# A change to a kernel

A Trainium2 kernel in Tile for eight cores. Each change is traced through the code before it is run; then its result is given, and at the end why.

## The inputs

From the reference program:

~~~python
D_MODEL = 1024
BATCH = 1
SEQ = 512
DEPTH = 1
GRID_W = 64
CTX_LEN = 256
N_HEADS = 8
N_KV_HEADS = 2
HEAD_DIM = 128
ROPE_THETA = 10000.0
Q_BLOCK = 128
CONV_DIM = 512
CONV_WIDTH = 31
FFN_DIM = 2816
FFN_CONV_WIDTH = 3
EPS = 1e-6
Q_DIM = N_HEADS * HEAD_DIM
KV_DIM = N_KV_HEADS * HEAD_DIM
IN_DIM = Q_DIM + 2 * KV_DIM + 2 * CONV_DIM + 2 * D_MODEL
SPLITS = (Q_DIM, Q_DIM + KV_DIM, Q_DIM + 2 * KV_DIM, Q_DIM + 2 * KV_DIM + 2 * CONV_DIM)
kernel_name = 'hybrid_gqa_conformer_convglu_dit_block'
_drawn_inputs = setup_float32
def setup_float32(seed: int = 0) -> dict:
    key = jax.random.key(0)
    ks = jax.random.split(key, 24)
    def nrm(k, shape, scale):
        return jax.random.normal(k, shape, jnp.float32) * scale
    return {
        'x': nrm(ks[0], (BATCH, SEQ, D_MODEL), 1.0),
        'c': nrm(ks[1], (BATCH, D_MODEL), 1.0),
        'ctx': nrm(ks[2], (BATCH, CTX_LEN, D_MODEL), 1.0),
        'c_ctx': nrm(ks[3], (D_MODEL,), 1.0),
        'w_mod': nrm(ks[4], (DEPTH, D_MODEL, 6 * D_MODEL), 0.5 * D_MODEL ** -0.5),
        'b_mod': nrm(ks[5], (DEPTH, 6 * D_MODEL), 0.02),
        'norm1_g': 1.0 + nrm(ks[6], (DEPTH, D_MODEL), 0.02),
        'w_in': nrm(ks[7], (DEPTH, D_MODEL, IN_DIM), D_MODEL ** -0.5),
        'q_norm_g': 1.0 + nrm(ks[8], (DEPTH, HEAD_DIM), 0.02),
        'k_norm_g': 1.0 + nrm(ks[9], (DEPTH, HEAD_DIM), 0.02),
        'w_attn_out': nrm(ks[10], (DEPTH, Q_DIM, D_MODEL), Q_DIM ** -0.5),
        'conv_dw_w': nrm(ks[11], (DEPTH, CONV_WIDTH, CONV_DIM), CONV_WIDTH ** -0.5),
        'conv_dw_b': nrm(ks[12], (DEPTH, CONV_DIM), 0.02),
        'conv_ln_g': 1.0 + nrm(ks[13], (DEPTH, CONV_DIM), 0.02),
        'conv_ln_b': nrm(ks[14], (DEPTH, CONV_DIM), 0.02),
        'w_conv_out': nrm(ks[15], (DEPTH, CONV_DIM, D_MODEL), CONV_DIM ** -0.5),
        'w_out': nrm(ks[16], (DEPTH, D_MODEL, D_MODEL), D_MODEL ** -0.5),
        'norm2_g': 1.0 + nrm(ks[17], (DEPTH, D_MODEL), 0.02),
        'w_up': nrm(ks[18], (DEPTH, D_MODEL, 2 * FFN_DIM), D_MODEL ** -0.5),
        'ffn_dw_w': nrm(ks[19], (DEPTH, FFN_CONV_WIDTH, FFN_DIM), FFN_CONV_WIDTH ** -0.5),
        'ffn_dw_b': nrm(ks[20], (DEPTH, FFN_DIM), 0.02),
        'w_down': nrm(ks[21], (DEPTH, FFN_DIM, D_MODEL), FFN_DIM ** -0.5),
        'final_g': 1.0 + nrm(ks[22], (D_MODEL,), 0.02),
    }
def setup_float32(seed=0):
    import zlib
    import numpy as np
    out = dict(_drawn_inputs(seed))
    spreads = {}
    factors = {'ctx': 8.0,
     'c_ctx': 3.155,
     'b_mod': 2.851,
     'norm1_g': 8.0,
     'q_norm_g': 8.0,
     'k_norm_g': 8.0,
     'conv_dw_b': 22.758,
     'conv_ln_g': 34.018,
     'conv_ln_b': 35.22,
     'norm2_g': 8.0,
     'ffn_dw_b': 23.725,
     'final_g': 8.132}
    for name, (base, spread) in spreads.items():
        noise = np.random.default_rng([zlib.crc32(name.encode()), seed]).standard_normal(out[name].shape)
        drawn = base * np.exp(spread * noise) if base else spread * noise
        out[name] = __import__('jax').numpy.asarray(drawn.astype(out[name].dtype))
    for name, factor in factors.items():
        out[name] = (out[name] * factor).astype(out[name].dtype)
    return out
def setup_inputs():
    return {k: jnp.asarray(v).astype(jnp.bfloat16) for k, v in setup_float32(0).items()}
~~~

## The kernel

This version passes the check below. Parts that the changes do not touch are left out, as marked.

~~~python
from contextlib import ExitStack
import ml_dtypes
import numpy as np
import concourse.bass as bass
from concourse import mybir
F32 = mybir.dt.float32
BF = mybir.dt.bfloat16
H16 = mybir.dt.float16
ACT = mybir.ActivationFunctionType
ALU = mybir.AluOpType
AX = mybir.AxisListType
EPS = 1e-6
GROUPS = [list(range(8))]
ALL = ("core_a", "core_b", "hbm")
def input_shard_spec():
    return {
        "x": (None, ALL, None),
        "ctx": (None, ALL, None),
        "c": (None, ALL),
        "c_ctx": (ALL,),
        "w_mod": (None, ALL, None),
        "conv_dw_w": (None, None, ALL),
# ... lines 23 to 26 left out
    }
def rope_tables():
    inv = 10000.0 ** (-np.arange(0, 64, 2, dtype=np.float64) / 64)
    t = np.arange(512)
    ang = np.concatenate([(t // 64)[:, None] * inv, (t % 64)[:, None] * inv], axis=1)
    ang = np.repeat(ang, 2, axis=1).T
    return np.cos(ang), np.sin(ang)
def kernel(tc, ins, outs):
    nc = tc.nc
    sp, act, dve, pool, pe = nc.sync, nc.scalar, nc.vector, nc.gpsimd, nc.tensor
# ... lines 37 to 49 left out
    c16 = nc.inline_tensor(np.concatenate([perm, eye, cos, sin], 1).astype(np.float16), name="c16")
# ... lines 51 to 53 left out
    pid = sp.partition_id()
    SC = 128.0 ** -0.5
    NC = [128, 128, 96]
    def bc(ap, axis, shape):
        return ap.unsqueeze(axis).broadcast_to(shape)
    with tc.sbuf_pool(name="sb", bufs=1) as sb:
        TAGS = {}
# ... lines 61 to 70 left out
        def T(shape, dt, name):
            if name in TAGS:
                return sb.tile(shape, dt, name=name, tag=TAGS[name][0], bufs=TAGS[name][1])
            return sb.tile(shape, dt, name=name)
        cur = [None, None]
        def P(shape, name, dt=F32, tag=None):
            tag = tag or cur[1][0]
            return cur[0].tile(shape, dt, name=name, tag=tag, bufs=dict(cur[1][1])[tag])
        w_in, w_mod = ins["w_in"][0], ins["w_mod"][0]
        xc = T([96, 1024], BF, "xc")
        cc2 = T([128, 2], BF, "cc2")
        wm = T([128, 6144], BF, "wm")
        prm = T([128, 256], H16, "prm")
        csq = T([128, 2, 512], H16, "csq")
        CBF = T([128, 448], BF, "CBF")
        csk = T([128, 2, 64], H16, "csk")
        wkv = T([128, 2, 8, 256], BF, "wkv")
        wq = T([128, 8, 128], BF, "wq")
        wug = T([128, 8, 384], BF, "wug")
        wao = T([128, 8, 1024], BF, "wao")
        wco = T([128, 4, 1024], BF, "wco")
        wo = T([128, 8, 1024], BF, "wo")
        wua = T([128, 8, 352], BF, "wua")
        wub = T([128, 8, 352], BF, "wub")
        fgb = T([128, 256], BF, "fgb")
        va = T([48, 128], BF, "va")
        va2 = T([18, 128], BF, "va2")
        wrm = T([128, 512], BF, "wrm")
        vb = T([64, 128], BF, "vb")
        vb2 = T([64, 128], BF, "vb2")
        ones = T([128, 128], BF, "ones")
# ... lines 102 to 107 left out
        sp.dma_start(out=xc[0:64, :], in_=ins["x"][0])
        pool.dma_start(out=CBF[:, 0:128], in_=cbf[:, 0:128])
        sp.dma_start(out=wm[:, 0:1024], in_=w_mod[:, 0:1024])
        sp.dma_start(out=wm[:, 1024:2048], in_=w_mod[:, 1024:2048])
        sp.dma_start(out=xc[64:96, :], in_=ins["ctx"][0])
# ... lines 113 to 115 left out
        pool.dma_start(out=va2[16:17, :], in_=ins["k_norm_g"][:, :])
        pool.dma_start(out=va2[17:18, :], in_=ins["q_norm_g"][:, :])
        def wslice(c0, n):
            return w_in[:, bass.ds(pid * n + c0, n)].rearrange("(k p) n -> p k n", p=128)
        w_kv = w_in[:, 1024:1536].rearrange("(k p) (v n) -> p v k n", p=128, v=2)
        for k in range(0, 8, 4):
            sp.dma_start(out=wkv[:, 0, k:k + 4, :], in_=w_kv[:, 0, k:k + 4, :])
        sp.dma_start(out=prm[:], in_=c16[:, 0:256])
        sp.dma_start(out=csk[:], in_=c16[:, 256:1280].rearrange("p (w t) -> p w t", w=2)[:, :, bass.ds(pid * 64, 64)])
        identb, id2h = CBF[:, 0:128], CBF[:, 128:192]
# ... lines 126 to 130 left out
        epsb = T([128, 1], F32, "epsb")
# ... lines 132 to 141 left out
        vr = T([128, 6, 128], BF, "vr")
        hr = T([128, 8, 8, 64], H16, "hr")
        cr = T([128, 4, 8 * 8], BF, "cr")
# ... lines 145 to 148 left out
        hm = h2r[:].bitcast(H16).rearrange("p r k t -> p (r k t)").rearrange("p (k t) -> p k t", k=8)
        ro = h2r[:].rearrange("p r k t -> p (r k t)").rearrange("p (w r f) -> p w r f", w=2, r=8)
        Pe = hr[:].rearrange("p r k t -> p (r k t)")[:, 0:3072].rearrange("p (i s) -> p i s", i=4)
        recvs = [mr, mr2, krx, krc, vr, hr, cr, gr, ar, h2r]
        with ExitStack() as stack, tc.manual_schedule(), tc.collective(replica_groups=GROUPS, shared_outs=[t[:] for t in recvs], sems=18) as cc:
            sems = iter(cc.sems)
            def exch(pairs, acq):
                s = next(sems)
                tot = 0
                for o, i, pat, kind in pairs:
                    kw = {kind: pat}
                    if "p j)" in pat:
                        kw["sizes"] = {"p": 16}
                    elif "(p j)" in pat:
                        kw["sizes"] = {"p": 16}
                    elif "(S q)" in pat:
                        kw["sizes"] = {"q": 16}
                    tot += cc.remote_dma_broadcast_einops(o, i, remote_sem=s, **kw)
                cc.wait_inc(s, tot, acquire=acq)
            def rsqrt(out, in_, tmp, scale, parts=128):
                act.activation(tmp, in_, ACT.Ln, bias=epsb[0:parts], scale=scale)
                act.activation(out, tmp, ACT.Exp, scale=-0.5)
            def pools(tags):
                if cur[0] is not None:
                    stack.close()
                cur[0] = stack.enter_context(tc.psum_pool(name="ps%d" % len(used), bufs=1))
                used.append(1)
                cur[1] = (tags[0][0], tags)
            used = []
            pools([("ps", 7), ("W", 1)])
            W = P([128, 512], "W", F32, "W")
            def warm(n, out=None):
                out = W[:] if out is None else out
                for _ in range(n):
                    pe.matmul(out, lhsT=ones[:], rhs=wrm[:, 0:out.shape[-1]], start=True, stop=True, skip_group_check=True)
            warm(15)
            vap = P([128, 48], "vap", BF)
            pe.transpose(vap[:], va[:], identb[0:48, 0:48])
            V = T([128, 48], F32, "V")
            dve.tensor_copy(V[:], vap[:])
# ... lines 189 to 208 left out
            mp = P([128, 16, 2], "mp")
# ... lines 210 to 212 left out
            dve.scalar_tensor_tensor(ms[:].rearrange("p (n v) -> p n v", v=2), bc(V[:, 0:16], 2, [128, 16, 2]), 0.125, mp[:], ALU.mult, ALU.add)
            exch([(mr[:], ms[:], "R p c -> S p R c", "repeat")], [mr[:]])
            dve.memset(wq[0:1, 0, 0:1], 0.0)
            for k in range(0, 8, 4):
                sp.dma_start(out=wq[:, k:k + 4, :], in_=wslice(0, 128)[:, k:k + 4, :])
            sp.dma_start(out=vb[11:42, 0:64], in_=ins["conv_dw_w"][0])
            sp.dma_start(out=vb[10:41, 64:128], in_=ins["conv_dw_w"][0])
            hp = []
            xn = T([128, 8, 64], H16, "xn")
            for q in range(2):
                t = P([128, 4, 96], "hp%d" % q)
# ... lines 224 to 231 left out
            va2p = P([128, 18], "va2p", BF)
            pe.transpose(va2p[:], va2[:], identb[0:18, 0:18])
            V2 = T([128, 18], F32, "V2")
            dve.tensor_copy(V2[:], va2p[:])
            warm(6)
            dve.memset(wkv[0:1, 1, 0, 0:1], 0.0)
            for k in range(0, 8, 4):
                sp.dma_start(out=wkv[:, 1, k:k + 4, :], in_=w_kv[:, 1, k:k + 4, :])
# ... lines 240 to 249 left out
            lnv = lambda n: ins[n][0].rearrange("(P j) -> j P", j=4)
            pool.dma_start(out=vb2[0:4, :], in_=lnv("conv_ln_g"))
            pool.dma_start(out=vb2[4:8, :], in_=lnv("conv_ln_b"))
            pool.dma_start(out=vb2[43:49, :], in_=ins["ffn_dw_w"][0, :, 0:256].rearrange("t (c p) -> c t p", c=2))
            pool.dma_start(out=vb2[49:52, 0:96], in_=ins["ffn_dw_w"][0, :, 256:352])
            pool.dma_start(out=vb2[52:54, :], in_=ins["ffn_dw_b"][0, 0:256].rearrange("(c p) -> c p", c=2))
            pool.dma_start(out=vb2[54:55, 0:96], in_=ins["ffn_dw_b"][:, 256:352])
# ... lines 257 to 261 left out
            def slab(dst, src, k):
                if k % 2 == 0 and dst is wao:
                    sp.dma_start(out=dst[:, k, :], in_=src[128 * k:128 * k + 128, :])
                else:
                    for e in range(2):
                        sp.dma_start(out=dst[:, k, 512 * e:512 * e + 512], in_=src[128 * k:128 * k + 128, 512 * e:512 * e + 512])
            for k in range(8):
                slab(wao, ins["w_attn_out"][0], k)
            for k in range(8):
                slab(wo, ins["w_out"][0], k)
            w_up = ins["w_up"][0]
            for k in range(0, 8, 2):
                for w, c0 in ((wua, 0), (wub, 2816)):
                    src = w_up[:, bass.ds(pid * 352 + c0, 352)].rearrange("(k p) n -> p k n", p=128)
                    sp.dma_start(out=w[:, k:k + 2, :], in_=src[:, k:k + 2, :])
# ... lines 277 to 287 left out
            for q in range(2):
# ... lines 289 to 296 left out
                for k in range(4):
                    act.activation(hT[:, 4 * q + k, 64:96], hp[q][:, k, 64:96], ACT.Identity,
                                   bias=msum[:, 4 * q + k, 1:2], scale=gs[:, 4 * q + k, 1:2])
            def modh(k, on_act=False):
                o, i = hm[:, k, :].rearrange("p (r t) -> p r t", r=8), hr[:, :, k, :]
                if on_act:
                    act.activation(o, i, ACT.Identity, bias=msum[:, k, 0:1], scale=gs[:, k, 0:1])
                else:
                    dve.tensor_scalar(o, i, gs[:, k, 0:1], msum[:, k, 0:1], ALU.mult, ALU.add)
            xtp = P([128, 8, 64], "xtp", BF)
            for k in range(8):
                pe.transpose(xtp[:, k, :], xc[0:64, 128 * k:128 * k + 128], identb[0:64, 0:64])
            kp = P([128, 2, 96], "kp")
# ... lines 310 to 316 left out
            act.copy(kf[:], kp[:])
# ... lines 318 to 324 left out
            vbp = P([128, 64], "vbp", BF)
            pe.transpose(vbp[:], vb[:], identb[0:64, 0:64])
            VB = T([128, 64], F32, "VB")
            act.copy(VB[:, 0:43], vbp[:, 0:43])
            D = T([128, 34, 64], BF, "D")
            ksp = P([128, 2, 96], "ksp")
            pe.matmul(ksp[:], lhsT=ones[:], rhs=ksq[:], start=True, stop=True)
            rop = P([128, 2, 64], "rop")
            pe.matmul(rop[:], lhsT=permk[:], rhs=kf[:, :, 0:64], start=True, stop=True)
            kl = T([128, 2, 96], F32, "kl")
            krs = T([128, 2, 96], F32, "krs")
            rsqrt(krs[:], ksp[:], kl[:], 1.0 / 128)
            act.copy(xT[:], xtp[:])
            act.activation(kg[:], kf[:, :, 64:96], ACT.Identity, scale=V2[:, 16:17])
            qp = P([128, 512], "qp")
            for k in range(8):
                pe.matmul(qp[:], lhsT=wq[:, k, :], rhs=hm[:, k, :], start=k == 0, stop=k == 7)
# ... lines 342 to 345 left out
            dve.tensor_tensor(kt2[:], rop[:], bc(csk[:, 1, :], 1, [128, 2, 64]), ALU.mult)
# ... lines 347 to 353 left out
            pool.tensor_tensor(D[:], bc(id2h, 1, [128, 34, 64]), bc(VB[:, 9:43], 2, [128, 34, 64]), ALU.mult)
            qsq = T([128, 512], BF, "qsq")
# ... lines 356 to 360 left out
            act.copy(qf[:], qp[:])
            dve.tensor_tensor(qsq[:], qf[:], qf[:], ALU.mult)
            vp = P([96, 256], "vp")
            for k in range(8):
                pe.matmul(vp[:], lhsT=hT[:, k, :], rhs=wkv[:, 1, k, :], start=k == 0, stop=k == 7)
            qro = P([128, 512], "qro")
            pe.matmul(qro[:], lhsT=permq[:], rhs=qf[:], start=True, stop=True)
            qsp = P([128, 512], "qsp")
            pe.matmul(qsp[:], lhsT=ones[:], rhs=qsq[:], start=True, stop=True)
            vd = T([96, 8, 128], BF, "vd")
            for h in range(2):
                act.copy(vd[:, 4 * h:4 * h + 4, :], bc(vp[:, 128 * h:128 * h + 128], 1, [96, 4, 128]))
            lnS = T([128, 1], F32, "lnS")
            dve.memset(lnS[:], float(np.log(SC)))
            act.activation(ql[:], qsp[:], ACT.Ln, bias=epsb[:], scale=1.0 / 128)
            act.activation(ql[:], ql[:], ACT.Exp, bias=lnS[:], scale=-0.5)
            dve.scalar_tensor_tensor(qt1[:], qf[:], V2[:, 17:18], csq[:, 0, :], ALU.mult, ALU.mult)
            dve.tensor_tensor(qt2[:], qro[:], csq[:, 1, :], ALU.mult)
            exch([(vr[:, 0:4, :], vd[0:64], "R (p j) S f -> S (R p) j f", "rearrange"),
                  (vr[:, 4:6, :], vd[64:96], "R (p j) S f -> S (R p) j f", "rearrange")], [vr[:]])
            pools([("S", 1), ("TX", 1), ("G0", 1), ("G1", 1), ("FB", 1)])
            up_ = P([128, 512], "up_", F32, "FB")
            bp_, ap_ = up_[:, 0:256], up_[:, 256:512]
            def ugen():
                for dst, c0 in ((bp_, 64), (ap_, 0)):
                    for k in range(8):
                        for e in range(2):
                            pe.matmul(dst[64 * e:64 * e + 64, :], lhsT=wug[:, k, c0:c0 + 64],
                                      rhs=hm[:, k, e::2], start=k == 0, stop=k == 7, skip_group_check=True)
                        yield
            gp = [P([128, 512], "gp0", F32, "G0"), P([128, 512], "gp1", F32, "G1")]
            def gmm():
                for w in range(2):
                    for k in range(8):
                        pe.matmul(gp[w][:], lhsT=wug[:, k, 128 + 128 * w:256 + 128 * w], rhs=hm[:, k, :], start=k == 0, stop=k == 7)
                        yield
            def step(g, n):
                for _ in range(n):
                    next(g, None)
# ... lines 400 to 407 left out
            SS = P([128, 1536], "SS", F32, "S")
            TX = P([128, 1024], "TX", F32, "TX")
            txv = TX[:, 0:768].rearrange("p (j q) -> p j q", j=6)
            ot = TX[:, 768:896]
            spare = TX[:, 896:1024]
            qi = [slice(128 * i, 128 * i + 128) for i in range(4)]
            xo = [0, 256]
            def S_(i):
                o = 768 * (i % 2)
                b = i % 2
                pe.matmul(SS[:, o + xo[b]:o + xo[b] + 512], lhsT=qT[:, qi[i]], rhs=kxf, start=True, stop=True, skip_group_check=True)
                c0 = o + (512 if b == 0 else 0)
                pe.matmul(SS[:, c0:c0 + 256], lhsT=qT[:, qi[i]], rhs=kcf, start=True, stop=True, skip_group_check=True)
            def M_(i):
                sv = SS[:, 768 * (i % 2):768 * (i % 2) + 768]
                dve.tensor_reduce(nm[:, i:i + 1], sv, AX.X, ALU.max, negate=True)
                act.activation(Pe[:, i, :], sv, ACT.Exp, bias=nm[:, i:i + 1], accum_out=sm[:, i:i + 1])
            def R_(i):
                dve.reciprocal(sm[:, i:i + 1], sm[:, i:i + 1])
                dve.tensor_scalar(dg[:, i, :], id16, sm[:, i:i + 1], None, ALU.mult)
            def X_(i):
                b = i % 2
                for j in range(6):
                    c0 = 512 if b == 0 else 0
                    src = Pe[:, i, xo[b] + j:xo[b] + 512:4] if j < 4 else Pe[:, i, c0 + j - 4:c0 + 256:2]
                    pe.matmul(txv[:, j, :], lhsT=src, rhs=dg[:, i, :], start=True, stop=True, skip_group_check=True)
            def C_(i):
                (dve.tensor_copy if i == 3 else act.copy)(pt[:, :, qi[i]], txv)
            def V_(i):
                for j in range(6):
                    pe.matmul(ot, lhsT=vr[:, j, :], rhs=pt[:, j, qi[i]], start=j == 0, stop=j == 5, skip_group_check=True)
                dve.tensor_copy(ao[:, qi[i]], ot)
# ... lines 440 to 442 left out
            dve.tensor_scalar(us[:], bp_, -40.0, None, ALU.max)
            act.activation(ub[:], us[:], ACT.Exp, scale=-1.0)
            act.activation(us[:], ub[:], ACT.Ln, bias=1.0)
            act.activation(ub[:], us[:], ACT.Exp, scale=-1.0)
            dve.tensor_tensor(qt2[:], qt1[:], qt2[:], ALU.add)
            dve.tensor_tensor(qT[:], qt2[:], ql[:], ALU.mult)
# ... lines 449 to 455 left out
            step(gg_, 3)
            cvp = P([128, 256], "cvp", F32, "FB")
            for d in range(17):
                pe.matmul(cvp[:], lhsT=D[:, 2 * d:2 * d + 2, :], rhs=hpad[:, d:d + 256], start=d == 0, stop=d == 16)
                if d == 8:
# ... lines 461 to 464 left out
            act.activation(cv[:, 1::2], cvp[0:64, :], ACT.Identity, bias=VB[0:64, 8:9])
            act.activation(cv[:, 0::2], cvp[64:128, :], ACT.Identity, bias=VB[64:128, 8:9])
            exch([(cr[:], cv[:].rearrange("c (s t) -> c s t", s=8), "R (p j) S t -> S (R p) j t", "rearrange")], [cr[:]])
# ... lines 468 to 471 left out
            X_(1)
            C_(1)
            S_(3)
            step(gg_, 2)
# ... lines 476 to 478 left out
            dve.tensor_copy(VB2[:], vbp2[:])
            VBh = T([128, 8], F32, "VBh")
            pool.tensor_scalar(VBh[:], VB2[:, 0:8], 0.5, None, ALU.mult)
# ... lines 482 to 484 left out
            mnp = P([128, 64], "mnp", F32, "FB")
# ... lines 486 to 495 left out
            step(gg_, 3)
# ... lines 497 to 504 left out
            X_(3)
# ... lines 506 to 513 left out
            step(gg_, 3)
# ... lines 515 to 522 left out
            step(gg_, 16)
            ge = T([128, 2, 512], H16, "ge")
            act.activation(ge[:, 0, :], gp[0][:], ACT.Tanh, scale=0.5)
            act.activation(ge[:, 1, :], gp[1][:], ACT.Tanh, scale=0.5)
# ... lines 527 to 533 left out
            pools([("ps", 6), ("FA", 1), ("FB", 1)])
            H = [slice(0, 4), slice(4, 8)]
# ... lines 536 to 623 left out
            hh = T([128, 3, 512], BF, "hh")
            def upmm(i, e):
                w, c = up[i]
                n = NC[c]
                for k in range(4 * e, 4 * e + 4):
                    pe.matmul(upt[i][0:n, :], lhsT=w[:, k, 128 * c:128 * c + n], rhs=h2r[:, :, k, :], start=k == 0, stop=k == 7)
            def glu(c, gg):
                n = NC[c]
                tok = lambda ap: ap.rearrange("p (s j q) -> p s j q", s=8, j=4)
                if c < 2:
                    dve.tensor_tensor(hh[0:n, c, :].rearrange("p (j s q) -> p s j q", s=8, j=4), tok(upt[2 * c + 1][0:n, :]), tok(gg[0:n, :]), ALU.mult)
                    return
                for j in range(4):
                    dve.tensor_tensor(hh[0:n, c, 128 * j:128 * j + 128].rearrange("p (s q) -> p s q", s=8),
                                      tok(upt[2 * c + 1][0:n, :])[:, :, j, :], tok(gg[0:n, :])[:, :, j, :], ALU.mult)
            def dconv(c):
                a = upt[2 * c]
                w0, w1, w2 = (VB2[:, 43 + 3 * c + t:44 + 3 * c + t] for t in range(3))
                t = T([128, 512], F32, "ct%d" % c)
                act.activation(t[:], a[:], ACT.Identity, bias=VB2[:, 52 + c:53 + c], scale=w1)
                dve.scalar_tensor_tensor(t[:, 1:512], a[:, 0:511], w0, t[:, 1:512], ALU.mult, ALU.add)
                dve.scalar_tensor_tensor(t[:, 0:511], a[:, 1:512], w2, t[:, 0:511], ALU.mult, ALU.add)
                return t
# ... lines 647 to 669 left out
            def down(j, cs_):
                for e in range(2):
                    if (j, e) not in dn:
                        dn[j, e] = P([128, 512], "dn%d%d" % (j, e))
                    for c in cs_:
                        n = NC[c]
                        pe.matmul(dn[j, e][:], lhsT=hh[0:n, c, 128 * j:128 * j + 128],
                                  rhs=wd[0:n, c, 512 * e:512 * e + 512], start=c == 0, stop=c == 2)
            def send(j):
                yo = T([128, 1024], BF, "yo%d" % j)
                for e in range(2):
                    he = slice(512 * e, 512 * e + 512)
                    dve.tensor_tensor(yo[:, he], dn[j, e][:], g2b[:, he], ALU.mult)
                    if j == 3:
                        exch([(yr[:, j, he], yo[:, he], "R (S q) f -> S (R q) f", "rearrange")], [yr[:, j, he]])
                if j < 3:
                    exch([(yr[:, j, :], yo[:], "R (S q) f -> S (R q) f", "rearrange")], [yr[:, j, :]])
            def reduce_(j):
                w = j // 2
                for h in range(4):
                    pe.matmul(Fp[w][32 * h:32 * h + 32, :], lhsT=selb[:, j, :], rhs=yr[:, j, 256 * h:256 * h + 256],
                              tile_position=(0, 32 * h), start=False, stop=j % 2 == 1, skip_group_check=True)
# ... lines 692 to 695 left out
            def final(w):
                fj, res = T([128, 256], BF, "fj%d" % w), T([128, 256], BF, "res%d" % w)
                act.activation(fj[:], Fp[w][:], ACT.Square, accum_out=fs[:, w:w + 1])
                ftp = P([128, 2], "ftp")
                pe.matmul(ftp[:, 0:1], lhsT=quad32[:], rhs=fs[:, w:w + 1], start=True, stop=True)
                rsqrt(fr[:, w:w + 1], ftp[:, 0:1], fs[:, w:w + 1], 1.0 / 1024)
                dve.scalar_tensor_tensor(res[:], Fp[w][:], fr[:, w:w + 1], fgb[:], ALU.mult, ALU.mult)
                exch([(ro[:, w, :, :], res[:], "R p f -> S p R f", "repeat")], [ro[:, w, :, :]])
            def store(w):
                for h in range(4):
                    (act if h % 2 and w else sp).dma_start(out=ov[w, h], in_=ro[32 * h:32 * h + 32, w, :, :])
# ... lines 707 to 726 left out
~~~

## The check

Each version is built for the chip and then run in the instruction-level simulator with its race detector on. The run must end, and the outputs must be finite and agree with the reference within bounds. A version can fail by a data race, a semaphore race, a deadlock, NaN or inf, wrong values, a read of memory that it has not written, or a refusal by the build. The simulator fills memory that was never written with NaN and refuses most reads of bytes that still belong to an earlier tile. Tile gives a tile its slot at its first write; tiles of one tag take their slots in the order in which the code first writes them, while other ready work may be reordered; a deadlock over slots is found when the kernel is built.

## Change 1, to the kernel above

~~~diff
--- before.py
+++ after.py
@@ -107,20 +107,19 @@
         pool.dma_start(out=cc2[:, 1:2], in_=ins["c_ctx"][:].unsqueeze(1))
         sp.dma_start(out=xc[0:64, :], in_=ins["x"][0])
         pool.dma_start(out=CBF[:, 0:128], in_=cbf[:, 0:128])
-        sp.dma_start(out=wm[:, 0:1024], in_=w_mod[:, 0:1024])
-        sp.dma_start(out=wm[:, 1024:2048], in_=w_mod[:, 1024:2048])
+        sp.dma_start(out=wm[:, 0:2048], in_=w_mod[:, 0:2048])
         sp.dma_start(out=xc[64:96, :], in_=ins["ctx"][0])
         act.dma_start(out=va[0:48, :], in_=ins["b_mod"][0].rearrange("(r p) -> r p", p=128))
         act.dma_start(out=va2[0:8, :], in_=ins["norm1_g"][0].rearrange("(r p) -> r p", p=128))
         act.dma_start(out=va2[8:16, :], in_=ins["norm2_g"][0].rearrange("(r p) -> r p", p=128))
+        act.dma_start(out=prm[:], in_=c16[:, 0:256])
         pool.dma_start(out=va2[16:17, :], in_=ins["k_norm_g"][:, :])
         pool.dma_start(out=va2[17:18, :], in_=ins["q_norm_g"][:, :])
         def wslice(c0, n):
             return w_in[:, bass.ds(pid * n + c0, n)].rearrange("(k p) n -> p k n", p=128)
         w_kv = w_in[:, 1024:1536].rearrange("(k p) (v n) -> p v k n", p=128, v=2)
-        for k in range(0, 8, 4):
-            sp.dma_start(out=wkv[:, 0, k:k + 4, :], in_=w_kv[:, 0, k:k + 4, :])
-        sp.dma_start(out=prm[:], in_=c16[:, 0:256])
+        sp.dma_start(out=wkv[:, 0, :, :], in_=w_kv[:, 0, :, :])
+        sp.dma_start(out=wq[:], in_=wslice(0, 128))
         sp.dma_start(out=csk[:], in_=c16[:, 256:1280].rearrange("p (w t) -> p w t", w=2)[:, :, bass.ds(pid * 64, 64)])
         identb, id2h = CBF[:, 0:128], CBF[:, 128:192]
         selb = CBF[:, 192:320].rearrange("p (j m) -> p j m", j=4)
@@ -168,24 +167,17 @@
             def rsqrt(out, in_, tmp, scale, parts=128):
                 act.activation(tmp, in_, ACT.Ln, bias=epsb[0:parts], scale=scale)
                 act.activation(out, tmp, ACT.Exp, scale=-0.5)
-            def pools(tags):
-                if cur[0] is not None:
-                    stack.close()
-                cur[0] = stack.enter_context(tc.psum_pool(name="ps%d" % len(used), bufs=1))
-                used.append(1)
-                cur[1] = (tags[0][0], tags)
-            used = []
-            pools([("ps", 7), ("W", 1)])
-            W = P([128, 512], "W", F32, "W")
+            cur[0] = stack.enter_context(tc.psum_pool(name="psA", bufs=1))
+            cur[1] = ("s2", [("s2", 2), ("TX", 1), ("OT", 1), ("FB", 1)])
+            PA, PB = P([128, 1024], "PA"), P([128, 1024], "PB")
+            PT = P([128, 1024], "PT", F32, "TX")
+            PO = P([128, 512], "PO", F32, "OT")
+            W = P([128, 512], "W", F32, "FB")
             def warm(n, out=None):
                 out = W[:] if out is None else out
                 for _ in range(n):
                     pe.matmul(out, lhsT=ones[:], rhs=wrm[:, 0:out.shape[-1]], start=True, stop=True, skip_group_check=True)
-            warm(15)
-            vap = P([128, 48], "vap", BF)
-            pe.transpose(vap[:], va[:], identb[0:48, 0:48])
-            V = T([128, 48], F32, "V")
-            dve.tensor_copy(V[:], vap[:])
+            warm(13)
             cs = T([128, 2], H16, "cs")
             ce = T([128, 2], F32, "ce")
             cl = T([128, 2], F32, "cl")
@@ -206,21 +198,20 @@
             dl = T([96, 96], BF, "dl")
             dve.tensor_scalar(dh[:], identb[0:96, 0:96], rs[:], None, ALU.mult)
             dve.scalar_tensor_tensor(dl[:], identb[0:96, 0:96], rs[:], dh[:], ALU.mult, ALU.subtract)
-            mp = P([128, 16, 2], "mp")
+            vap = PT[:, 0:24].bitcast(BF)
+            pe.transpose(vap, va[:], identb[0:48, 0:48])
+            V = T([128, 48], F32, "V")
+            dve.tensor_copy(V[:], vap)
+            mp = PA[:, 0:32].rearrange("p (n v) -> p n v", v=2)
             for n in range(16):
                 pe.matmul(mp[:, n, :], lhsT=wm[:, 128 * n:128 * n + 128], rhs=cs[:], start=True, stop=True)
             ms = T([128, 32], F32, "ms")
-            dve.scalar_tensor_tensor(ms[:].rearrange("p (n v) -> p n v", v=2), bc(V[:, 0:16], 2, [128, 16, 2]), 0.125, mp[:], ALU.mult, ALU.add)
+            dve.scalar_tensor_tensor(ms[:].rearrange("p (n v) -> p n v", v=2), bc(V[:, 0:16], 2, [128, 16, 2]), 0.125, mp, ALU.mult, ALU.add)
             exch([(mr[:], ms[:], "R p c -> S p R c", "repeat")], [mr[:]])
-            dve.memset(wq[0:1, 0, 0:1], 0.0)
-            for k in range(0, 8, 4):
-                sp.dma_start(out=wq[:, k:k + 4, :], in_=wslice(0, 128)[:, k:k + 4, :])
-            sp.dma_start(out=vb[11:42, 0:64], in_=ins["conv_dw_w"][0])
-            sp.dma_start(out=vb[10:41, 64:128], in_=ins["conv_dw_w"][0])
             hp = []
             xn = T([128, 8, 64], H16, "xn")
             for q in range(2):
-                t = P([128, 4, 96], "hp%d" % q)
+                t = (PA[:, 512:896] if q == 0 else PB[:, 0:384]).rearrange("p (k t) -> p k t", k=4)
                 hp.append(t)
                 for k in range(4):
                     xk = xc[:, 512 * q + 128 * k:512 * q + 128 * k + 128]
@@ -229,14 +220,18 @@
                 sl = slice(4 * q, 4 * q + 4)
                 act.copy(xn[:, sl, :], t[:, :, 0:64])
                 exch([(hr[:, :, sl, :], xn[:, sl, :], "R p k t -> S p R k t", "repeat")], [hr[:, :, sl, :]])
-            va2p = P([128, 18], "va2p", BF)
-            pe.transpose(va2p[:], va2[:], identb[0:18, 0:18])
+            va2p = PT[:, 32:41].bitcast(BF)
+            pe.transpose(va2p, va2[:], identb[0:18, 0:18])
             V2 = T([128, 18], F32, "V2")
-            dve.tensor_copy(V2[:], va2p[:])
-            warm(6)
+            dve.tensor_copy(V2[:], va2p)
+            xtp = PT[:, 512:768].bitcast(BF).rearrange("p (k t) -> p k t", k=8)
+            for k in range(8):
+                pe.transpose(xtp[:, k, :], xc[0:64, 128 * k:128 * k + 128], identb[0:64, 0:64])
+            warm(4)
             dve.memset(wkv[0:1, 1, 0, 0:1], 0.0)
-            for k in range(0, 8, 4):
-                sp.dma_start(out=wkv[:, 1, k:k + 4, :], in_=w_kv[:, 1, k:k + 4, :])
+            sp.dma_start(out=vb[11:42, 0:64], in_=ins["conv_dw_w"][0])
+            sp.dma_start(out=vb[10:41, 64:128], in_=ins["conv_dw_w"][0])
+            sp.dma_start(out=wkv[:, 1, :, :], in_=w_kv[:, 1, :, :])
             sp.dma_start(out=vb[8:9, 0:64], in_=ins["conv_dw_b"][:, :])
             sp.dma_start(out=vb[8:9, 64:128], in_=ins["conv_dw_b"][:, :])
             sp.dma_start(out=CBF[:, 128:448], in_=cbf[:, 128:448])
@@ -247,33 +242,11 @@
             for w in range(2):
                 for k in range(0, 8, 2):
                     sp.dma_start(out=wug[:, k:k + 2, 128 + 128 * w:256 + 128 * w], in_=wslice(2560 + 1024 * w, 128)[:, k:k + 2, :])
-            lnv = lambda n: ins[n][0].rearrange("(P j) -> j P", j=4)
-            pool.dma_start(out=vb2[0:4, :], in_=lnv("conv_ln_g"))
-            pool.dma_start(out=vb2[4:8, :], in_=lnv("conv_ln_b"))
-            pool.dma_start(out=vb2[43:49, :], in_=ins["ffn_dw_w"][0, :, 0:256].rearrange("t (c p) -> c t p", c=2))
-            pool.dma_start(out=vb2[49:52, 0:96], in_=ins["ffn_dw_w"][0, :, 256:352])
-            pool.dma_start(out=vb2[52:54, :], in_=ins["ffn_dw_b"][0, 0:256].rearrange("(c p) -> c p", c=2))
-            pool.dma_start(out=vb2[54:55, 0:96], in_=ins["ffn_dw_b"][:, 256:352])
             w_co = ins["w_conv_out"][0].rearrange("(P j) n -> P j n", j=4)
             for c0 in range(2048, 6144, 512):
                 sp.dma_start(out=wm[:, c0:c0 + 512], in_=w_mod[:, c0:c0 + 512])
             for j in range(4):
                 sp.dma_start(out=wco[:, j, :], in_=w_co[:, j, :])
-            def slab(dst, src, k):
-                if k % 2 == 0 and dst is wao:
-                    sp.dma_start(out=dst[:, k, :], in_=src[128 * k:128 * k + 128, :])
-                else:
-                    for e in range(2):
-                        sp.dma_start(out=dst[:, k, 512 * e:512 * e + 512], in_=src[128 * k:128 * k + 128, 512 * e:512 * e + 512])
-            for k in range(8):
-                slab(wao, ins["w_attn_out"][0], k)
-            for k in range(8):
-                slab(wo, ins["w_out"][0], k)
-            w_up = ins["w_up"][0]
-            for k in range(0, 8, 2):
-                for w, c0 in ((wua, 0), (wub, 2816)):
-                    src = w_up[:, bass.ds(pid * 352 + c0, 352)].rearrange("(k p) n -> p k n", p=128)
-                    sp.dma_start(out=w[:, k:k + 2, :], in_=src[:, k:k + 2, :])
             permk = T([128, 128], H16, "permk")
             permq = T([128, 128], H16, "permq")
             pool.tensor_scalar(permk[:], perm16, V2[:, 16:17], None, ALU.mult)
@@ -303,10 +276,7 @@
                     act.activation(o, i, ACT.Identity, bias=msum[:, k, 0:1], scale=gs[:, k, 0:1])
                 else:
                     dve.tensor_scalar(o, i, gs[:, k, 0:1], msum[:, k, 0:1], ALU.mult, ALU.add)
-            xtp = P([128, 8, 64], "xtp", BF)
-            for k in range(8):
-                pe.transpose(xtp[:, k, :], xc[0:64, 128 * k:128 * k + 128], identb[0:64, 0:64])
-            kp = P([128, 2, 96], "kp")
+            kp = PO[:, 0:192].rearrange("p (h t) -> p h t", h=2)
             for k in range(8):
                 for h in range(2):
                     pe.matmul(kp[:, h, :], lhsT=wkv[:, 0, k, 128 * h:128 * h + 128], rhs=hT[:, k, :], start=k == 0 and h == 0, stop=k == 7, skip_group_check=True)
@@ -314,7 +284,7 @@
             kg = T([128, 2, 32], F32, "kg")
             ksq = T([128, 2, 96], BF, "ksq")
             modh(3, True)
-            act.copy(kf[:], kp[:])
+            act.copy(kf[:], kp)
             for k in range(3):
                 modh(k)
             dve.tensor_tensor(ksq[:], kf[:], kf[:], ALU.mult)
@@ -322,28 +292,26 @@
                 modh(k)
             modh(7, True)
             xT = T([128, 8, 64], BF, "xT")
-            vbp = P([128, 64], "vbp", BF)
-            pe.transpose(vbp[:], vb[:], identb[0:64, 0:64])
-            VB = T([128, 64], F32, "VB")
-            act.copy(VB[:, 0:43], vbp[:, 0:43])
-            D = T([128, 34, 64], BF, "D")
-            ksp = P([128, 2, 96], "ksp")
-            pe.matmul(ksp[:], lhsT=ones[:], rhs=ksq[:], start=True, stop=True)
-            rop = P([128, 2, 64], "rop")
-            pe.matmul(rop[:], lhsT=permk[:], rhs=kf[:, :, 0:64], start=True, stop=True)
+            ksp = PA[:, 0:192].rearrange("p (h t) -> p h t", h=2)
+            pe.matmul(ksp, lhsT=ones[:], rhs=ksq[:], start=True, stop=True)
+            rop = PT[:, 128:256].rearrange("p (h t) -> p h t", h=2)
+            pe.matmul(rop, lhsT=permk[:], rhs=kf[:, :, 0:64], start=True, stop=True)
             kl = T([128, 2, 96], F32, "kl")
             krs = T([128, 2, 96], F32, "krs")
-            rsqrt(krs[:], ksp[:], kl[:], 1.0 / 128)
-            act.copy(xT[:], xtp[:])
+            rsqrt(krs[:], ksp, kl[:], 1.0 / 128)
             act.activation(kg[:], kf[:, :, 64:96], ACT.Identity, scale=V2[:, 16:17])
-            qp = P([128, 512], "qp")
+            qp = PB[:, 512:1024]
             for k in range(8):
-                pe.matmul(qp[:], lhsT=wq[:, k, :], rhs=hm[:, k, :], start=k == 0, stop=k == 7)
+                pe.matmul(qp, lhsT=wq[:, k, :], rhs=hm[:, k, :], start=k == 0, stop=k == 7)
+            vbp = PT[:, 64:96].bitcast(BF)
+            pe.transpose(vbp, vb[:], identb[0:64, 0:64])
+            VB = T([128, 64], F32, "VB")
+            D = T([128, 34, 64], BF, "D")
             kd = T([128, 8, 96], H16, "kd")
             kt1 = T([128, 2, 64], F32, "kt1")
             kt2 = T([128, 2, 64], F32, "kt2")
             dve.tensor_tensor(kt1[:], kf[:, :, 0:64], bc(csk[:, 0, :], 1, [128, 2, 64]), ALU.mult)
-            dve.tensor_tensor(kt2[:], rop[:], bc(csk[:, 1, :], 1, [128, 2, 64]), ALU.mult)
+            dve.tensor_tensor(kt2[:], rop, bc(csk[:, 1, :], 1, [128, 2, 64]), ALU.mult)
             dve.tensor_tensor(kt1[:], kt1[:], kt2[:], ALU.add)
             for h in range(2):
                 g = slice(4 * h, 4 * h + 4)
@@ -352,33 +320,35 @@
             exch([(krx[:], kd[:, :, 0:64], "R p S t -> S p R t", "rearrange"),
                   (krc[:], kd[:, :, 64:96], "R p S t -> S p R t", "rearrange")], [krx[:], krc[:]])
             pool.tensor_tensor(D[:], bc(id2h, 1, [128, 34, 64]), bc(VB[:, 9:43], 2, [128, 34, 64]), ALU.mult)
+            lnv = lambda n: ins[n][0].rearrange("(P j) -> j P", j=4)
+            pool.dma_start(out=vb2[0:4, :], in_=lnv("conv_ln_g"))
+            pool.dma_start(out=vb2[4:8, :], in_=lnv("conv_ln_b"))
+            pool.dma_start(out=vb2[43:49, :], in_=ins["ffn_dw_w"][0, :, 0:256].rearrange("t (c p) -> c t p", c=2))
+            pool.dma_start(out=vb2[49:52, 0:96], in_=ins["ffn_dw_w"][0, :, 256:352])
+            pool.dma_start(out=vb2[52:54, :], in_=ins["ffn_dw_b"][0, 0:256].rearrange("(c p) -> c p", c=2))
+            pool.dma_start(out=vb2[54:55, 0:96], in_=ins["ffn_dw_b"][:, 256:352])
             qsq = T([128, 512], BF, "qsq")
             qf = T([128, 512], H16, "qf")
             qt1 = T([128, 512], F32, "qt1")
             qt2 = T([128, 512], F32, "qt2")
             qT = T([128, 512], H16, "qT")
             ql = T([128, 512], F32, "ql")
-            act.copy(qf[:], qp[:])
+            act.copy(qf[:], qp)
+            act.copy(VB[:, 0:43], vbp[:, 0:43])
             dve.tensor_tensor(qsq[:], qf[:], qf[:], ALU.mult)
-            vp = P([96, 256], "vp")
-            for k in range(8):
-                pe.matmul(vp[:], lhsT=hT[:, k, :], rhs=wkv[:, 1, k, :], start=k == 0, stop=k == 7)
-            qro = P([128, 512], "qro")
-            pe.matmul(qro[:], lhsT=permq[:], rhs=qf[:], start=True, stop=True)
-            qsp = P([128, 512], "qsp")
-            pe.matmul(qsp[:], lhsT=ones[:], rhs=qsq[:], start=True, stop=True)
-            vd = T([96, 8, 128], BF, "vd")
-            for h in range(2):
-                act.copy(vd[:, 4 * h:4 * h + 4, :], bc(vp[:, 128 * h:128 * h + 128], 1, [96, 4, 128]))
+            qro = PB[:, 0:512]
+            pe.matmul(qro, lhsT=permq[:], rhs=qf[:], start=True, stop=True)
+            qsp = PA[:, 512:1024]
+            pe.matmul(qsp, lhsT=ones[:], rhs=qsq[:], start=True, stop=True)
             lnS = T([128, 1], F32, "lnS")
             dve.memset(lnS[:], float(np.log(SC)))
-            act.activation(ql[:], qsp[:], ACT.Ln, bias=epsb[:], scale=1.0 / 128)
+            act.activation(ql[:], qsp, ACT.Ln, bias=epsb[:], scale=1.0 / 128)
             act.activation(ql[:], ql[:], ACT.Exp, bias=lnS[:], scale=-0.5)
             dve.scalar_tensor_tensor(qt1[:], qf[:], V2[:, 17:18], csq[:, 0, :], ALU.mult, ALU.mult)
-            dve.tensor_tensor(qt2[:], qro[:], csq[:, 1, :], ALU.mult)
-            exch([(vr[:, 0:4, :], vd[0:64], "R (p j) S f -> S (R p) j f", "rearrange"),
-                  (vr[:, 4:6, :], vd[64:96], "R (p j) S f -> S (R p) j f", "rearrange")], [vr[:]])
-            pools([("S", 1), ("TX", 1), ("G0", 1), ("G1", 1), ("FB", 1)])
+            dve.tensor_tensor(qt2[:], qro, csq[:, 1, :], ALU.mult)
+            vp = PO[0:96, 256:512]
+            for k in range(8):
+                pe.matmul(vp, lhsT=hT[:, k, :], rhs=wkv[:, 1, k, :], start=k == 0, stop=k == 7)
             up_ = P([128, 512], "up_", F32, "FB")
             bp_, ap_ = up_[:, 0:256], up_[:, 256:512]
             def ugen():
@@ -388,11 +358,12 @@
                             pe.matmul(dst[64 * e:64 * e + 64, :], lhsT=wug[:, k, c0:c0 + 64],
                                       rhs=hm[:, k, e::2], start=k == 0, stop=k == 7, skip_group_check=True)
                         yield
-            gp = [P([128, 512], "gp0", F32, "G0"), P([128, 512], "gp1", F32, "G1")]
+            gp = []
             def gmm():
                 for w in range(2):
+                    gp.append(P([128, 1024], "gp%d" % w)[:, 0:512])
                     for k in range(8):
-                        pe.matmul(gp[w][:], lhsT=wug[:, k, 128 + 128 * w:256 + 128 * w], rhs=hm[:, k, :], start=k == 0, stop=k == 7)
+                        pe.matmul(gp[w], lhsT=wug[:, k, 128 + 128 * w:256 + 128 * w], rhs=hm[:, k, :], start=k == 0, stop=k == 7)
                         yield
             def step(g, n):
                 for _ in range(n):
@@ -405,47 +376,45 @@
             dg = T([128, 4, 128], H16, "dg")
             pt = T([128, 6, 512], BF, "pt")
             ao = T([128, 512], BF, "ao")
-            SS = P([128, 1536], "SS", F32, "S")
-            TX = P([128, 1024], "TX", F32, "TX")
-            txv = TX[:, 0:768].rearrange("p (j q) -> p j q", j=6)
-            ot = TX[:, 768:896]
-            spare = TX[:, 896:1024]
+            sx, tx, ot = {}, {}, {}
             qi = [slice(128 * i, 128 * i + 128) for i in range(4)]
-            xo = [0, 256]
             def S_(i):
-                o = 768 * (i % 2)
-                b = i % 2
-                pe.matmul(SS[:, o + xo[b]:o + xo[b] + 512], lhsT=qT[:, qi[i]], rhs=kxf, start=True, stop=True, skip_group_check=True)
-                c0 = o + (512 if b == 0 else 0)
-                pe.matmul(SS[:, c0:c0 + 256], lhsT=qT[:, qi[i]], rhs=kcf, start=True, stop=True, skip_group_check=True)
+                sx[i] = P([128, 1024], "sx")
+                pe.matmul(sx[i][:, 0:512], lhsT=qT[:, qi[i]], rhs=kxf, start=True, stop=True)
+                pe.matmul(sx[i][:, 512:768], lhsT=qT[:, qi[i]], rhs=kcf, start=True, stop=True)
             def M_(i):
-                sv = SS[:, 768 * (i % 2):768 * (i % 2) + 768]
-                dve.tensor_reduce(nm[:, i:i + 1], sv, AX.X, ALU.max, negate=True)
-                act.activation(Pe[:, i, :], sv, ACT.Exp, bias=nm[:, i:i + 1], accum_out=sm[:, i:i + 1])
+                dve.tensor_reduce(nm[:, i:i + 1], sx[i][:, 0:768], AX.X, ALU.max, negate=True)
+                act.activation(Pe[:, i, :], sx[i][:, 0:768], ACT.Exp, bias=nm[:, i:i + 1], accum_out=sm[:, i:i + 1])
             def R_(i):
                 dve.reciprocal(sm[:, i:i + 1], sm[:, i:i + 1])
                 dve.tensor_scalar(dg[:, i, :], id16, sm[:, i:i + 1], None, ALU.mult)
             def X_(i):
-                b = i % 2
+                tx[i] = P([128, 8, 128], "tx", F32, "TX")
                 for j in range(6):
-                    c0 = 512 if b == 0 else 0
-                    src = Pe[:, i, xo[b] + j:xo[b] + 512:4] if j < 4 else Pe[:, i, c0 + j - 4:c0 + 256:2]
-                    pe.matmul(txv[:, j, :], lhsT=src, rhs=dg[:, i, :], start=True, stop=True, skip_group_check=True)
+                    src = Pe[:, i, j:512:4] if j < 4 else Pe[:, i, 508 + j:768:2]
+                    pe.matmul(tx[i][:, j, :], lhsT=src, rhs=dg[:, i, :], start=True, stop=True)
             def C_(i):
-                (dve.tensor_copy if i == 3 else act.copy)(pt[:, :, qi[i]], txv)
+                (dve.tensor_copy if i == 3 else act.copy)(pt[:, :, qi[i]], tx[i][:, 0:6, :])
             def V_(i):
+                ot[i] = P([128, 128], "ot", F32, "OT")
                 for j in range(6):
-                    pe.matmul(ot, lhsT=vr[:, j, :], rhs=pt[:, j, qi[i]], start=j == 0, stop=j == 5, skip_group_check=True)
-                dve.tensor_copy(ao[:, qi[i]], ot)
+                    pe.matmul(ot[i][:], lhsT=vr[:, j, :], rhs=pt[:, j, qi[i]], start=j == 0, stop=j == 5)
+                dve.tensor_copy(ao[:, qi[i]], ot[i][:])
             ub = T([128, 256], F32, "ub")
             us = T([128, 256], F32, "us")
             step(ug, 8)
+            dve.tensor_tensor(qt2[:], qt1[:], qt2[:], ALU.add)
             dve.tensor_scalar(us[:], bp_, -40.0, None, ALU.max)
+            dve.tensor_tensor(qT[:], qt2[:], ql[:], ALU.mult)
             act.activation(ub[:], us[:], ACT.Exp, scale=-1.0)
             act.activation(us[:], ub[:], ACT.Ln, bias=1.0)
             act.activation(ub[:], us[:], ACT.Exp, scale=-1.0)
-            dve.tensor_tensor(qt2[:], qt1[:], qt2[:], ALU.add)
-            dve.tensor_tensor(qT[:], qt2[:], ql[:], ALU.mult)
+            vd = T([96, 8, 128], BF, "vd")
+            for h in range(2):
+                act.copy(vd[:, 4 * h:4 * h + 4, :], bc(vp[:, 128 * h:128 * h + 128], 1, [96, 4, 128]))
+            act.copy(xT[:], xtp)
+            exch([(vr[:, 0:4, :], vd[0:64], "R (p j) S f -> S (R p) j f", "rearrange"),
+                  (vr[:, 4:6, :], vd[64:96], "R (p j) S f -> S (R p) j f", "rearrange")], [vr[:]])
             step(ug, 4)
             S_(0)
             step(ug, 4)
@@ -453,35 +422,42 @@
             M_(0)
             dve.tensor_tensor(hpad[:, 8:264], ap_, ub[:], ALU.mult)
             M_(1)
-            step(gg_, 3)
             cvp = P([128, 256], "cvp", F32, "FB")
             for d in range(17):
                 pe.matmul(cvp[:], lhsT=D[:, 2 * d:2 * d + 2, :], rhs=hpad[:, d:d + 256], start=d == 0, stop=d == 16)
-                if d == 8:
+                if d == 7:
                     R_(0)
                     X_(0)
                     C_(0)
             cv = T([64, 512], BF, "cv")
-            act.activation(cv[:, 1::2], cvp[0:64, :], ACT.Identity, bias=VB[0:64, 8:9])
-            act.activation(cv[:, 0::2], cvp[64:128, :], ACT.Identity, bias=VB[64:128, 8:9])
-            exch([(cr[:], cv[:].rearrange("c (s t) -> c s t", s=8), "R (p j) S t -> S (R p) j t", "rearrange")], [cr[:]])
             S_(2)
             R_(1)
             V_(0)
             M_(2)
+            act.activation(cv[:, 1::2], cvp[0:64, :], ACT.Identity, bias=VB[0:64, 8:9])
+            dve.tensor_scalar(cv[:, 0::2], cvp[64:128, :], VB[64:128, 8:9], None, ALU.add)
+            exch([(cr[:], cv[:].rearrange("c (s t) -> c s t", s=8), "R (p j) S t -> S (R p) j t", "rearrange")], [cr[:]])
+            dve.memset(wao[0:1, 0, 0:1], 0.0)
+            def slab(dst, src, k):
+                if k % 2 == 0:
+                    sp.dma_start(out=dst[:, k, :], in_=src[128 * k:128 * k + 128, :])
+                else:
+                    for e in range(2):
+                        sp.dma_start(out=dst[:, k, 512 * e:512 * e + 512], in_=src[128 * k:128 * k + 128, 512 * e:512 * e + 512])
+            for k in range(8):
+                slab(wao, ins["w_attn_out"][0], k)
             X_(1)
             C_(1)
             S_(3)
-            step(gg_, 2)
             vbp2 = P([128, 64], "vbp2", BF, "FB")
             pe.transpose(vbp2[:], vb2[:], identb[0:64, 0:64])
             VB2 = T([128, 64], F32, "VB2")
-            dve.tensor_copy(VB2[:], vbp2[:])
             VBh = T([128, 8], F32, "VBh")
-            pool.tensor_scalar(VBh[:], VB2[:, 0:8], 0.5, None, ALU.mult)
             R_(2)
             V_(1)
             M_(3)
+            dve.tensor_copy(VB2[:], vbp2[:])
+            pool.tensor_scalar(VBh[:], VB2[:, 0:8], 0.5, None, ALU.mult)
             mnp = P([128, 64], "mnp", F32, "FB")
             for j in range(4):
                 pe.matmul(mnp[:], lhsT=o512[:], rhs=cr[:, j, :], start=j == 0, stop=j == 3)
@@ -493,7 +469,6 @@
             pool.tensor_tensor(xsq[:], xcn[:], xcn[:], ALU.mult)
             X_(2)
             C_(2)
-            step(gg_, 3)
             mp2 = P([128, 32], "mp2", F32, "FB")
             for n in range(32):
                 pe.matmul(mp2[:, n:n + 1], lhsT=wm[:, 2048 + 128 * n:2176 + 128 * n], rhs=cs[:, 0:1], start=True, stop=True)
@@ -502,6 +477,7 @@
             dve.scalar_tensor_tensor(ms2[:], V[:, 16:48], 0.125, mp2[:], ALU.mult, ALU.add)
             exch([(mr2[:], ms2[:], "R p c -> S p R c", "repeat")], [mr2[:]])
             V_(2)
+            step(gg_, 3)
             X_(3)
             C_(3)
             vrp = P([128, 64], "vrp", F32, "FB")
@@ -511,7 +487,7 @@
             vrs = T([128, 64], F32, "vrs")
             rsqrt(vrs[:], vrp[:], vl[:], 1.0)
             act.preload_act_table_set("exp_and_others")
-            step(gg_, 3)
+            step(gg_, 4)
             z = T([128, 4, 64], F32, "z")
             tz = T([128, 4, 64], F32, "tz")
             sl_ = T([128, 4, 64], BF, "sl_")
@@ -520,10 +496,18 @@
             pool.tensor_tensor(z[:], z[:], bc(VBh[:, 4:8], 2, [128, 4, 64]), ALU.add)
             V_(3)
             exch([(ar[:], ao[:].rearrange("p (s t) -> p s t", s=8), "R p S t -> S p R t", "rearrange")], [ar[:]])
+            dve.memset(wo[0:1, 0, 0:1], 0.0)
+            for k in range(8):
+                slab(wo, ins["w_out"][0], k)
+            w_up = ins["w_up"][0]
+            for k in range(0, 8, 2):
+                for w, c0 in ((wua, 0), (wub, 2816)):
+                    src = w_up[:, bass.ds(pid * 352 + c0, 352)].rearrange("(k p) n -> p k n", p=128)
+                    sp.dma_start(out=w[:, k:k + 2, :], in_=src[:, k:k + 2, :])
             step(gg_, 16)
             ge = T([128, 2, 512], H16, "ge")
-            act.activation(ge[:, 0, :], gp[0][:], ACT.Tanh, scale=0.5)
-            act.activation(ge[:, 1, :], gp[1][:], ACT.Tanh, scale=0.5)
+            act.activation(ge[:, 0, :], gp[0], ACT.Tanh, scale=0.5)
+            act.activation(ge[:, 1, :], gp[1], ACT.Tanh, scale=0.5)
             exch([(gr[:, :, w, :], ge[:, w, :].rearrange("p (s t) -> p s t", s=8), "R p S t -> S p R t", "rearrange")
                   for w in range(2)], [gr[:]])
             act.activation(tz[:], z[:], ACT.Tanh)
@@ -531,7 +515,9 @@
             dve.scalar_tensor_tensor(sl_[:], tz[:], 1.0, z[:], ALU.add, ALU.mult)
             D3 = T([128, 3, 128], BF, "D3")
             pool.tensor_tensor(D3[:], bc(identb, 1, [128, 3, 128]), bc(VB2[:, 49:52], 2, [128, 3, 128]), ALU.mult)
-            pools([("ps", 6), ("FA", 1), ("FB", 1)])
+            stack.close()
+            cur[0] = stack.enter_context(tc.psum_pool(name="psB", bufs=1))
+            cur[1] = ("ps", [("ps", 6), ("FA", 1), ("FB", 1)])
             H = [slice(0, 4), slice(4, 8)]
             mt = T([128, 8, 64], F32, "mt")
             mm = T([128, 8, 64], BF, "mm")
~~~

### Trace

1. The diff in order, no judgement.
- Hunk 1: `wm[:, 0:2048]`, `wkv[:, 0]` and `wq` become single SP DMAs; `prm` moves to the ACT queue.
- Hunk 2: `pools` gives way to PSUM pool psA with tags s2 (2 slots), TX, OT and FB; PA, PB, PT, PO and W are made; `warm(13)`; `vap` leaves.
- Hunk 3: `vap` becomes `PT[:, 0:24]`, `mp` becomes `PA[:, 0:32]`, the two hp groups become `PA[:, 512:896]` and `PB[:, 0:384]`; the wq and vb loads leave.
- Hunk 4: `va2p` becomes `PT[:, 32:41]`, `xtp` moves up into `PT[:, 512:768]`; the vb loads land here.
- Hunk 5: the vb2 loads and the wao, wo, w_up loads leave.
- Hunk 6: `kp` becomes `PO[:, 0:192]`.
- Hunk 7: `ksp`, `rop`, `qp` and `vbp` become slices of PA, PT, PB and PT; `act.copy(VB...)` and the xT copy leave; VB and D are still made.
- Hunk 8: after the D line come the vb2 DMAs, `act.copy(qf...)` and then `act.copy(VB...)`; qro, qsp and vp become slices; the vd copies and the vr exchange leave.
- Hunks 9 to 11: gp, sx, tx and ot become tiles made on demand; vd, xT and the vr exchange land after `step(ug, 8)`.
- Later hunks: cv's second half goes to DVE, slabs are delayed behind memsets, gg steps are regrouped, pool psB is opened.

2. PSUM space of psA. A bank is 2 KiB per partition. s2 is 1024 F32 = 4096 bytes = 2 banks, times 2 slots = 4. TX is 2 banks, OT 1, FB 1. The sum is 8 of 8 banks. psB has 6 + 1 + 1 = 8 after `stack.close()`. Both fit.

3. Slot rotation, s2. First writes in code order: PA by mp, PB by the second hp group, then sx0, one line left out between the two diff hunks (presumably `S_(1)`), sx2, sx3, gp0, gp1. sx0 and sx1 take the slots of PA and PB: PA's last reader is `act.activation(ql[:], qsp, ...)` and PB's is qro's read into qt2, both before `S_(0)`. sx2 can take sx0's slot, read by `M_(0)`, which comes earlier. gp0 is made at the first `step(gg_, 3)`, after `V_(2)`, and can take sx2's slot, read by `M_(2)`. gp1 can take sx3's, read by `M_(3)`. No cycle shows. The gg steps are 3 + 4 + 16, more than the 16 yields, so both gp tiles exist before `ge` reads them.

4. Tags TX, OT and FB. tx0 waits for PT; the last PT read is `act.copy(xT[:], xtp)`, before `X_(0)`. ot0 waits for PO; the vd copies precede `V_(0)`. FB goes W, up_, cvp, vbp2, mnp, mp2, vrp; `hpad[:, 8:264]` reads up_ before cvp's first matmul. These close.

5. Do the shared banks break an accumulation? The Trainium skill's PSUM page says a `first_mm` clears written-bits over the whole bank and the quadrants. PA's second bank holds hp group 0, then qsp after hp's reads. PO is one bank: kp's group has `start=k == 0 and h == 0` only, so h = 1, k = 0 finds bits clear and overwrites; vp at columns 256:512 starts after kp has stopped, and kp's data stays. PB's first bank holds hp group 1 then qro; the second holds qp. PT's first bank holds transposes and the single-shot rop. No group is open while another clears its bits.

6. Are the bitcast transposes well placed? vap is 48 BF in 96 bytes, va2p 18 in 36, vbp 64 in 128; each starts at a multiple of 4 bytes and has an even count, the aligned-pair case. Column ranges 0:24, 32:41, 64:96 and 128:256 do not meet. Different engines on PT's first bank are serialised within the tensor.

7. Attention reindexing. SS used a swapped order for odd i; now x is always 0:512 and ctx 512:768. `Pe[:, i, 508 + j:768:2]` gives starts 512 and 513 for j = 4, 5, each 128 long; `j:512:4` is 128 long. vr rows 0:4 are x and 4:6 ctx. Consistent for i = 0, 1, 2, 3. `sx[i][:, 0:512]` fills one bank and 512:768 sits in the next, so no matmul crosses.

8. Moved reads of VB. Who writes it before the first read? In the code before, `act.copy(VB[:, 0:43], vbp[:, 0:43])` stood straight after `VB = T([128, 64], F32, "VB")`, ahead of D. In the new order the lines are:
   - `pe.transpose(vbp, vb[:], identb[0:64, 0:64])`
   - `VB = T([128, 64], F32, "VB")`, which writes nothing
   - kt1, kt2, the kd lines, the krx and krc exchange
   - `pool.tensor_tensor(D[:], bc(id2h, 1, [128, 34, 64]), bc(VB[:, 9:43], 2, [128, 34, 64]), ALU.mult)`
   - six pool DMAs into vb2, then T() calls
   - `act.copy(qf[:], qp)`
   - `act.copy(VB[:, 0:43], vbp[:, 0:43])`

   The D line is unmoved context and the copy now stands below it. The only printed writer of columns 9:43 is that copy.

9. Could dependency order save it? Dependencies follow the traced accesses: a read traced before a write gives write-after-read, so the ACT copy waits on the Pool read and not the reverse. Reordering of ready work cannot carry the copy ahead of D either. Two lines between, inside the kd part, are left out; they sit among the kd scaling and nothing printed ties them to VB. So at the D line VB has no written bytes: 34 columns on 128 partitions are unwritten, or belong to whichever tile last used that place.

10. What follows from it? If VB lies on fresh memory the read meets NaN fill. If the place held an earlier tile, those bytes are refused. Either way the bad read is the first event, before cvp consumes D.

11. Remaining places. VB column 8 is read by cv after the copy, so it is good. V and V2 are copied before their readers. `dve.tensor_scalar(cv[:, 0::2], cvp[64:128, :], VB[64:128, 8:9], ...)` has one PSUM tensor input and a pointer scalar, legal for VectorE. `VBh` follows the VB2 copy. wq's single DMA precedes the qp matmuls. `prm` on ACT is a plain load. `spare` and `TX` are gone; no printed line uses them afterwards.

12. Forecast. The D build reads `VB[:, 9:43]` ahead of its only printed write on every schedule, so this fault is certain and comes first. It is expected as a read of memory never written. A build refusal of a read from a slotless tile, or NaN reported downstream, is a lesser possibility.

Verdict before the run: it reads memory that it has not written, or goes out of bounds (chance of passing: 3 in 100).

### Result

The version read memory that it had not written, or went out of bounds.

~~~text
concourse.bass_interp.WorkerFailure: Worker process crashed during simulation: 1 (exit code 1), 2 (exit code 1), 3 (exit code 1), 4 (exit code 1), 5 (exit code 1), 6 (exit code 1), 8 (exit code 1)
Worker 1 raised RuntimeError: Attempt to read data for sbuf tensor VB_367 (id: 68) accessed memory that's uninitialized
(The other workers' errors are in this exception's `raised`, and on stderr.)
~~~

## Trying a fix

Step 8 found this fault: the uninitialized SBUF tensor `VB_367` is `VB`, read at columns 9:43 by the Pool line that builds `D`, above its copy. The copy must be traced before that read; directly above it keeps the first-write order of `D` and `qf`.

~~~diff
--- before.py
+++ after.py
@@ -320,4 +320,5 @@
             exch([(krx[:], kd[:, :, 0:64], "R p S t -> S p R t", "rearrange"),
                   (krc[:], kd[:, :, 64:96], "R p S t -> S p R t", "rearrange")], [krx[:], krc[:]])
+            act.copy(VB[:, 0:43], vbp[:, 0:43])
             pool.tensor_tensor(D[:], bc(id2h, 1, [128, 34, 64]), bc(VB[:, 9:43], 2, [128, 34, 64]), ALU.mult)
             lnv = lambda n: ins[n][0].rearrange("(P j) -> j P", j=4)
@@ -335,5 +336,4 @@
             ql = T([128, 512], F32, "ql")
             act.copy(qf[:], qp)
-            act.copy(VB[:, 0:43], vbp[:, 0:43])
             dve.tensor_tensor(qsq[:], qf[:], qf[:], ALU.mult)
             qro = PB[:, 0:512]
~~~

The copy now writes columns 0:43 before the Pool read of 9:43, so Tile makes Pool wait for ScalarE. It needs the `vbp` transpose and the `vb` loads, all traced above it, so it adds no cycle. Space totals and exchanges do not change. The stop came before attention, so a second fault in the moved loads or on left-out lines could still show. That is the main risk, and a moderate one. Chance of passing: 84 in 100.

The patched version passed the check.

The run confirms that the patch cures the fault and that no second fault hid behind it; the patched version was not run on a chip. `act.copy(VB[:, 0:43], vbp[:, 0:43])` is one line moved, and the order it adds, Pool after ScalarE, is what `D` needs. It gives up the change's choice to let `act.copy(qf[:], qp)` go first on ScalarE.

## Why change 1 failed

The bytes of a tile that a line reads must, for most reads and for the `D` line's here, be written by an earlier line; bytes that nothing reads may stay unwritten. The rule comes from the code's order and Tile's tracking: a write traced after a read waits for that read, never the reverse. Before the change, the copy stood straight after `VB` was made, above D; the change put it below D's read.

A chip would be harmed too (not run): D would multiply `id2h` by leftover SBUF bytes, and cvp's matmuls take their weights from D, so the convolution would be wrong.

The trace in hindsight. The forecast before the first run was right, by the real cause. Steps 8 and 9 decided it, and both hold.

Step 1 misnumbers its later hunks: it skips the seventh, which only changes `act.copy(kf[:], kp)`, so what it calls hunks 7 and 8 are the eighth and ninth. The changes it describes are right.

Step 3 presumed a left-out `S_(1)`, step 9 judged two left-out kd lines by the code around them, and step 10 left the fate of the stale bytes open; the message settles that as uninitialized memory. The patched version keeps the slot rotation, bitcast slices and attention indexing of steps 3 to 7 and passes, so the check finds no failure hiding in those.

To carry over. When a change moves the copy that fills a tile, look for every reader that stayed in place, such as the D line here, and confirm that the write still stands above it in the code; Tile cannot order a read after a write that comes later.
